# A change to a kernel

A Trainium2 kernel in raw Bass. Each change is traced through the code before it is run; then its result is given, and at the end why.

## The inputs

From the reference program:

~~~python
D_MODEL = 1024
BATCH = 1
SEQ = 256
DEPTH = 1
CHUNK = 64
RNN_WIDTH = 1024
RNN_BLOCKS = 16
RNN_BLOCK_DIM = RNN_WIDTH // RNN_BLOCKS
CONV_WIDTH = 4
LRU_C = 8.0
FOX_HEADS = 16
FOX_HEAD_DIM = 64
FOX_WIDTH = FOX_HEADS * FOX_HEAD_DIM
QUERY_BLOCK = 128
N_BRANCHES = 2
IN_COLS = 2 * RNN_WIDTH + 3 * FOX_WIDTH + FOX_HEADS + N_BRANCHES * D_MODEL
N_EXPERTS = 32
TOP_K = 4
D_FF = 1024
SWIGLU_LIMIT = 7.0
SWIGLU_ALPHA = 1.702
RMS_EPS = 1e-6
kernel_name = "hybrid_rglru_fox_moe_block"
_drawn_inputs = setup_inputs
def setup_inputs(seed: int = 0) -> dict:
    key = jax.random.key(seed)
    ks = jax.random.split(key, 24)
    f32 = jnp.float32
    nrm = lambda k, shape, scale: jax.random.normal(k, shape, f32) * scale
    u = jax.random.uniform(ks[9], (RNN_WIDTH,), f32, 0.9, 0.999)
    sig_l = u ** (1.0 / LRU_C)
    lru_lambda = jnp.log(sig_l) - jnp.log1p(-sig_l)
    return {
        "x": nrm(ks[0], (BATCH, SEQ, D_MODEL), 1.0),
        "g_mix": 1.0 + nrm(ks[1], (D_MODEL,), 0.02),
        "w_in": nrm(ks[2], (D_MODEL, IN_COLS), D_MODEL ** -0.5),
        "conv_w": nrm(ks[3], (CONV_WIDTH, RNN_WIDTH), CONV_WIDTH ** -0.5),
        "conv_b": nrm(ks[4], (RNN_WIDTH,), 0.01),
        "w_rg": nrm(ks[5], (RNN_BLOCKS, RNN_BLOCK_DIM, RNN_BLOCK_DIM), RNN_BLOCK_DIM ** -0.5),
        "b_rg": nrm(ks[6], (RNN_WIDTH,), 0.01),
        "w_ig": nrm(ks[7], (RNN_BLOCKS, RNN_BLOCK_DIM, RNN_BLOCK_DIM), RNN_BLOCK_DIM ** -0.5),
        "b_ig": nrm(ks[8], (RNN_WIDTH,), 0.01),
        "lru_lambda": lru_lambda,
        "b_f": 2.0 + nrm(ks[10], (FOX_HEADS,), 0.1),
        "w_lru_out": nrm(ks[11], (RNN_WIDTH, D_MODEL), RNN_WIDTH ** -0.5),
        "w_fox_out": nrm(ks[12], (FOX_WIDTH, D_MODEL), FOX_WIDTH ** -0.5),
        "w_o": nrm(ks[13], (D_MODEL, D_MODEL), D_MODEL ** -0.5),
        "g_ffn": 1.0 + nrm(ks[14], (D_MODEL,), 0.02),
        "w_router": nrm(ks[15], (D_MODEL, N_EXPERTS), D_MODEL ** -0.5),
        "b_router": nrm(ks[16], (N_EXPERTS,), 0.01),
        "w_gate_up": nrm(ks[17], (N_EXPERTS, D_MODEL, 2 * D_FF), D_MODEL ** -0.5),
        "b_gate_up": nrm(ks[18], (N_EXPERTS, 2 * D_FF), 0.01),
        "w_down": nrm(ks[19], (N_EXPERTS, D_FF, D_MODEL), D_FF ** -0.5),
        "b_down": nrm(ks[20], (N_EXPERTS, D_MODEL), 0.01),
        "g_final": 1.0 + nrm(ks[21], (D_MODEL,), 0.02),
    }
def setup_inputs(seed=0):
    import zlib
    import numpy as np
    out = dict(_drawn_inputs(seed))
    spreads = {}
    factors = {'b_rg': 26.616, 'b_ig': 25.74, 'b_gate_up': 8.0, 'b_down': 8.0, 'g_final': 20.972}
    for name, (base, spread) in spreads.items():
        noise = np.random.default_rng([zlib.crc32(name.encode()), seed]).standard_normal(out[name].shape)
        drawn = base * np.exp(spread * noise) if base else spread * noise
        out[name] = __import__('jax').numpy.asarray(drawn.astype(out[name].dtype))
    for name, factor in factors.items():
        out[name] = (out[name] * factor).astype(out[name].dtype)
    return out
~~~

## The kernel

This version passes the check below. Parts that the changes do not touch are left out, as marked.

~~~python
import math
from contextlib import ExitStack
import numpy as np
import concourse.bass as bass
from concourse import mybir
F32 = mybir.dt.float32
F32R = mybir.dt.float32r
I32 = mybir.dt.int32
ALU = mybir.AluOpType
ACT = mybir.ActivationFunctionType
AX = mybir.AxisListType
P = 128
S, D = 256, 1024
TT = S // P
KT = D // P
HEADS, HD = 16, 64
N_EXP, TOP_K, FF = 32, 4, 1024
CONV = 4
RMS_EPS = 1e-6
LRU_C = 8.0
LIMIT, ALPHA = 7.0, 1.702
MASKED = -1e30
BIG = 3.0e38
CC = 256
CHUNK = 2048
RING = 12
MIX_RING = 8
SLOTS = 64
ROUNDS = S // SLOTS
PAIRS = N_EXP // 2
GU_CHUNKS, DN_CHUNKS = KT, KT // 2
EXP_CHUNKS = GU_CHUNKS + DN_CHUNKS
assert EXP_CHUNKS == RING
C_LRU, C_K, C_Q, C_V, C_LG, C_GL, C_GF, C_WL, C_WF, C_WO = (4 * i for i in range(10))
MIX_CHUNKS = 40
W_IN_COL = {C_LRU: 0, C_K: 3072, C_Q: 2048, C_V: 4096, C_LG: 1024, C_GL: 5136, C_GF: 6160}
F_COL = 5120
assert MIX_CHUNKS % MIX_RING == 0
EXTRA = (0, 1, 2, 8, 9)
NVEC = 80
V_GMIX, V_CONVW, V_CONVB, V_BRG, V_BIG, V_LAM, V_GFFN = 0, 8, 40, 48, 56, 64, 72
def hybrid_block(nc, x, g_mix, w_in, conv_w, conv_b, w_rg, b_rg, w_ig, b_ig, lru_lambda, b_f,
# ... lines 43 to 45 left out
    with ctx:
        def sb(name, shape, dt=F32):
            return ctx.enter_context(nc.sbuf_tensor(name, shape, dt))
        def bank(name):
            return ctx.enter_context(nc.psum_tensor(name, [P, 512], F32))
        def sem(name):
            return ctx.enter_context(nc.semaphore(name))
        def alias(name, shape, dt, at):
            return nc.alloc_sbuf_tensor_at(name, shape, dt, offset=at)
        BUF = 4 * CHUNK
        PADDED = 4 * KT * (S + CONV - 1)
# ... lines 57 to 59 left out
        def take(n=BUF):
            at = where[0]
            where[0] += n
            return at
# ... lines 64 to 67 left out
        x_sb = alias("x_sb", [P, TT, D], F32, take())
# ... lines 69 to 74 left out
        XC = alias("XC", [P, KT, S], F32, xc_at)
        r_at, i_at = take(), take()
        R = alias("R", [P, KT, S], F32, r_at)
        I = alias("I", [P, KT, S], F32, i_at)
        y_hi = alias("y_hi", [P, KT, S], F32R, r_at)
        y_lo = alias("y_lo", [P, KT, S], F32R, i_at)
        LG = alias("LG", [P, KT, S], F32, take())
        q_at = take()
        Q = alias("Q", [P, KT, S], F32, q_at)
        k_at = take()
        K = alias("K", [P, KT, S], F32, k_at)
        v_at = take()
        V = alias("V", [P, TT, D], F32, v_at)
        gl_at = take()
        GL = alias("GL", [P, KT, S], F32, gl_at)
        GF = alias("GF", [P, KT, S], F32, lp_at)
        L = sb("L", [P, 2, 3 * P])
        PT = sb("PT", [P, 2, 3 * P])
        causal = sb("causal", [P, 3 * P])
        ident = sb("ident", [P, P])
        pick = sb("pick", [P, N_EXP + 2])
        rest_row = sb("rest_row", [P, 1])
        same_half = sb("same_half", [P, P])
        rows = sb("rows", [NVEC, P])
        vec = sb("vec", [P, NVEC])
        wf = sb("wf", [P, KT, HEADS])
        wr = sb("wr", [P, KT, N_EXP])
        neg8 = sb("neg8", [HEADS, HEADS])
        iota = sb("iota", [P, 2, SLOTS])
        stat = sb("stat", [P, 96])
        lam = sb("lam", [P, 5, KT])
        bf = sb("bf", [HEADS, 1])
        brt = sb("brt", [P, N_EXP])
        epsc = sb("epsc", [P, 1])
        flag = sb("flag", [1, 4])
        flag_i = sb("flag_i", [1, 1], I32)
        cumf = sb("cumf", [HEADS, S])
        def flat(t):
            return t[:, :, :].rearrange("p a b -> p (a b)")
        wrg_bd = flat(GL)[:, 0:1024].rearrange("p (j o) -> p j o", j=KT)
        wig_bd = flat(GL)[:, 1024:2048].rearrange("p (j o) -> p j o", j=KT)
        fz = flat(LG)[0:HEADS, 0:2048].rearrange("p (n s) -> p n s", n=8)
        hT32 = XC
        mult = flat(lru_pad)[:, 0:2048].rearrange("p (j s) -> p j s", j=KT)
        xs = flat(K).rearrange("p (t d) -> p t d", t=TT)
        a_sq = flat(GL)[:, 0:2048].rearrange("p (j s) -> p j s", j=KT)
        mg = XC
        tmp = GL[:, 0:2, :]
        h2 = alias("h2", [P, TT, D], F32, hh_at)
# ... lines 124 to 130 left out
        gffn_b = flat(LG)[:, 0:1024]
# ... lines 132 to 138 left out
        Y = mo[:, 512:1024]
# ... lines 140 to 146 left out
        EW = N_EXP + TOP_K
# ... lines 148 to 158 left out
        ps = [bank("s0"), bank("s1")]
        pt, po = bank("pt"), bank("po")
        ga, gb = bank("ga"), bank("gb")
        ob = [po, ga]
        acc = [[ps[0], ps[1]], [pt, po]]
        loaded = [sem(f"slot{i}_loaded") for i in range(RING)]
        extra_loaded = {c: sem(f"extra{c}_loaded") for c in EXTRA}
        x_loaded = [sem(f"x{t}_loaded") for t in range(TT)]
        rows_loaded, gatew_loaded, small_loaded, late_loaded, gfin_loaded = (
            sem(n) for n in ("rows_loaded", "gatew_loaded", "small_loaded", "late_loaded", "gfin_loaded"))
        ident_ready, pick_ready, causal_ready, neg8_ready, iota_ready, tri_ready, ones_ready, gatew_zeroed = (
            sem(n) for n in ("ident_ready", "pick_ready", "causal_ready", "neg8_ready", "iota_ready", "tri_ready", "ones_ready",
                             "gatew_zeroed"))
        gp_step, act_step, dve_step = sem("gp_step"), sem("act_step"), sem("dve_step")
        chunk_done = sem("chunk_done")
        hi_ready, lo_dve_ready, lo_pool_ready = sem("hi_ready"), sem("lo_dve_ready"), sem("lo_pool_ready")
        act_evac, dve_evac = sem("act_evac"), sem("dve_evac")
        hT32_ready, hT_hi_ready, hT_lo_ready = sem("hT32_ready"), sem("hT_hi_ready"), sem("hT_lo_ready")
# ... lines 177 to 186 left out
        f_psum, f_exp, cum_ready, s_psum, logits_ready, exp_ready, p_ready, pt_psum, pt_ready, o_psum, o_evac = (
            sem(n) for n in ("f_psum", "f_exp", "cum_ready", "s_psum", "logits_ready", "exp_ready", "p_ready", "pt_psum",
                             "pt_ready", "o_psum", "o_evac"))
        sumsq2, sumsq2_ready, rms2, rs2_ready, h2_scaled, bgu_part_ready, bgu_split, rest_row_ready, h2T_psum, h2T_ready, router_psum, neg_top, exp_top, mask_ready, pos_psum = (
            sem(n) for n in ("sumsq2", "sumsq2_ready", "rms2", "rs2_ready", "h2_scaled", "bgu_part_ready", "bgu_split", "rest_row_ready", "h2T_psum", "h2T_ready", "router_psum", "neg_top",
                             "exp_top", "mask_ready", "pos_psum"))
        h2_ready = [sem(f"h2_ready{t}") for t in range(TT)]
# ... lines 194 to 205 left out
        def mixer_chunk_src(c):
            g = c // 4 * 4
            if g in W_IN_COL:
                w, col = w_in, W_IN_COL[g] + (c - g) * CC
            else:
                w, col = {C_WL: w_lru_out, C_WF: w_fox_out, C_WO: w_o}[g], (c - g) * CC
            return w[:, col:col + CC].rearrange("(k p) n -> p k n", p=P)
        @block.sync
        def _(sp):
            for t in range(TT):
                sp.dma_start(x_sb[:, t, :], x[0, t * P:(t + 1) * P, :]).then_inc(x_loaded[t], 16)
            for src, r0 in ((g_mix, V_GMIX), (conv_b, V_CONVB), (b_rg, V_BRG), (b_ig, V_BIG), (lru_lambda, V_LAM), (g_ffn, V_GFFN)):
                sp.dma_start(rows[r0:r0 + KT, :], src.rearrange("(j p) -> j p", p=P)).then_inc(rows_loaded, 16)
            sp.dma_start(rows[8:40, :], conv_w.rearrange("w (j p) -> (w j) p", p=P)).then_inc(rows_loaded, 16)
            for c in range(MIX_CHUNKS):
                if c == 2:
                    sp.dma_start(wf[:, :, :], w_in[:, F_COL:F_COL + HEADS].rearrange("(k p) n -> p k n", p=P)).then_inc(small_loaded, 16)
                    sp.dma_start(bf[:, :], b_f.rearrange("(h a) -> h a", a=1)).then_inc(small_loaded, 16)
                    sp.dma_start(wr[:, :, :], w_router.rearrange("(k p) n -> p k n", p=P)).then_inc(small_loaded, 16)
                    sp.dma_start(brt[:, :], b_router.rearrange("(a n) -> a n", a=1).broadcast_to([P, N_EXP])).then_inc(small_loaded, 16)
                if c >= MIX_RING:
                    sp.wait_ge(lo_dve_ready, c - MIX_RING + 1)
                    sp.wait_ge(lo_pool_ready, c - MIX_RING + 1)
                sp.dma_start(ring[:, c % MIX_RING, :].rearrange("p (k n) -> p k n", k=KT),
                             mixer_chunk_src(c)).then_inc(loaded[c % MIX_RING], 16)
            def load_chunk(e, c, buf, loaded_sem):
                if c < GU_CHUNKS:
                    src = w_gate_up[bass.ds(e, 1), c * P:(c + 1) * P, :].rearrange("e p n -> p (e n)")
                else:
                    j = c - GU_CHUNKS
                    src = w_down[bass.ds(e, 1), 2 * j * P:2 * (j + 1) * P, :].rearrange("e (i p) n -> p (e i) n", p=P)
                    buf = buf.rearrange("p (i n) -> p i n", i=2)
                sp.dma_start(buf, src).then_inc(loaded_sem, 16)
            def ring_after_split(e, c):
                sp.wait_ge(lo_dve_ready, MIX_CHUNKS - MIX_RING + c + 1)
                sp.wait_ge(lo_pool_ready, MIX_CHUNKS - MIX_RING + c + 1)
                load_chunk(e, c, ring[:, c, :], loaded[c])
            def load_extra(c):
                load_chunk(0, c, extra[c][:, :], extra_loaded[c])
# ... lines 245 to 265 left out
            def load_expert(e, first, chunks=range(EXP_CHUNKS)):
                for c in chunks:
                    sp.wait_ge(chunk_done, first + (c - RING + 1))
                    load_chunk(e, c, ring[:, c, :], loaded[c])
# ... lines 270 to 284 left out
        def _(g):
            steps = [0]
            def link(ins):
                steps[0] += 1
                ins.then_inc(gp_step, 1)
                g.wait_ge(gp_step, steps[0])
# ... lines 291 to 300 left out
            for r0 in range(0, P, N_EXP):
# ... lines 302 to 305 left out
                else:
                    ins.then_inc(pick_ready, 1)
            link(g.memset(same_half[:, :], 0.0))
            for h in (0, SLOTS):
                g.memset(same_half[h:h + SLOTS, h:h + SLOTS], 1.0).then_inc(pick_ready, 1)
                g.wait_ge(pick_ready, 2 + h // SLOTS)
            link(g.memset(causal[:, :], 0.0))
            for k0 in (0, 2 * P):
                g.affine_select(out=causal[:, k0:k0 + P], in_=causal[:, k0:k0 + P], compare_op=ALU.is_ge, fill=MASKED,
                                base=0, pattern=[[-1, P]], channel_multiplier=1).then_inc(causal_ready, 1)
            link(g.memset(neg8[:, :], 0.0))
            g.affine_select(out=neg8[:, :], in_=neg8[:, :], compare_op=ALU.not_equal, fill=-math.sqrt(HD), base=0,
                            pattern=[[-1, HEADS]], channel_multiplier=1).then_inc(neg8_ready, 1)
            g.iota(iota[:, :, :], pattern=[[0, 2], [1, SLOTS]], base=0, channel_multiplier=0,
                   allow_small_or_imprecise_dtypes=True).then_inc(iota_ready, 1)
            def split_upper(c):
                g.wait_ge(hi_ready, c + 1)
                src = ring[:, c % MIX_RING, :].rearrange("p (k n) -> p k n", k=KT)
                g.tensor_tensor(w_lo[c % 2][:, KT // 2:, :], src[:, KT // 2:, :], w_hi[c % 2][:, KT // 2:, :].bitcast(F32),
                                ALU.subtract).then_inc(lo_pool_ready, 1)
            for c in range(30):
                split_upper(c)
            g.wait_ge(ylru_ready, 1)
            g.dma_start(gffn_b, g_ffn.rearrange("(a n) -> a n", a=1).broadcast_to([P, D])).then_inc(late_loaded, 16)
            g.dma_start(bdn, b_down[:, :]).then_inc(late_loaded, 16)
            g.wait_ge(o_hi_ready, 1)
            g.tensor_tensor(hT_lo[:, 0:6, :], Q[:, 0:6, :], hT_hi[:, 0:6, :].bitcast(F32), ALU.subtract).then_inc(o_lo_ready, 1)
            for c in range(30, 34):
                split_upper(c)
# ... lines 335 to 352 left out
        def _(act):
            steps = [0]
            def link(ins):
                steps[0] += 1
                ins.then_inc(act_step, 1)
                act.wait_ge(act_step, steps[0])
# ... lines 359 to 364 left out
            def evac(c):
                g, j = c // 4 * 4, c % 4
                act.wait_ge(chunk_done, c + 1)
                src = pj[c % 2][:, :].rearrange("p (a s) -> p a s", a=2)
                if g == C_V:
                    dst = V[:, :, j * CC:(j + 1) * CC]
                elif g == C_LRU:
                    dst = lru_pad[:, 2 * j:2 * j + 2, CONV - 1:]
                else:
                    dst = {C_K: K, C_Q: Q, C_LG: LG, C_GL: GL, C_GF: GF}[g][:, 2 * j:2 * j + 2, :]
                act.activation(dst, src, ACT.Identity).then_inc(act_evac, 1)
            def split(c):
                act.wait_ge(loaded[c % MIX_RING], 16 * (c // MIX_RING + 1))
                if c >= 2:
                    act.wait_ge(chunk_done, c - 1)
                act.activation(w_hi[c % 2][:, :, :], ring[:, c % MIX_RING, :].rearrange("p (k n) -> p k n", k=KT),
                               ACT.Identity).then_inc(hi_ready, 1)
            def after_chunk(c):
                if c + 2 < MIX_CHUNKS:
                    split(c + 2)
                if c < C_WL:
                    evac(c)
            split(0)
            for j in range(4):
                act.wait_ge(hT32_ready, 2 * j + 2)
                act.activation(hT_hi[:, 2 * j:2 * j + 2, :], hT32[:, 2 * j:2 * j + 2, :], ACT.Identity).then_inc(hT_hi_ready, 1)
            split(1)
            for c in range(4):
                after_chunk(c)
            act.wait_ge(f_psum, 1)
            act.wait_ge(small_loaded, 64)
            link(act.activation(fz[:, 0, :], ga[0:HEADS, 0:S], ACT.Identity, bias=bf[:, 0:1]))
            link(act.activation(fz[:, 1, :], fz[:, 0, :], ACT.Abs))
            act.activation(fz[:, 2, :], fz[:, 1, :], ACT.Exp, scale=-1.0).then_inc(f_exp, 1)
            act.wait_ge(lam_abs, 1)
            act.activation(lam[:, 1, :], lam[:, 0, :], ACT.Exp, scale=-1.0).then_inc(lam_exp, 1)
            for j in range(KT):
                after_chunk(C_K + j)
                act.wait_ge(gates_psum, j + 1)
                b = (ga, gb)[j % 2]
                act.activation(R[:, j, :], b[:, 0:S], ACT.Sigmoid, bias=vec[:, V_BRG + j:V_BRG + j + 1]).then_inc(ri_ready, 1)
                act.activation(I[:, j, :], b[:, S:2 * S], ACT.Sigmoid, bias=vec[:, V_BIG + j:V_BIG + j + 1]).then_inc(ri_ready, 1)
            act.wait_ge(loga_ready, KT)
            act.activation(mult, R[:, :, :], ACT.Tanh).then_inc(tanh_ready, 1)
# ... lines 409 to 476 left out
                def hg_copy(b):
                    act.wait_ge(gathered, b + 1)
                    act.activation(hg[:, 0:KT // 2, :, :], ga[:, :].rearrange("p (k i s) -> p k i s", i=2, s=SLOTS),
                                   ACT.Identity).then_inc(hg_ready, 1)
                def sigmoid_of(n):
                    act.wait_ge(gate_ready, n + 1)
                    act.activation(sig, gate, ACT.Sigmoid, scale=ALPHA).then_inc(sig_ready, 1)
                def moves_of(n):
                    act.wait_ge(act_transposed, n + 1)
                    act.activation(actT, ga[:, :].rearrange("p (j h s) -> p j h s", h=2, s=SLOTS), ACT.Identity).then_inc(actT_ready, 1)
                    act.wait_ge(chunk_done, n * EXP_CHUNKS + MIX_CHUNKS + EXP_CHUNKS)
                    act.activation(Y, gb[:, :], ACT.Identity).then_inc(y_ready, 1)
# ... lines 489 to 509 left out
            for t in range(TT):
# ... lines 511 to 515 left out
                act.activation(stat[:, 64 + t:65 + t], stat[:, 66 + t:67 + t], ACT.Sqrt, scale=1.0 / D,
                               bias=epsc[:, 0:1]).then_inc(rms3, 1)
        @block.vector
        def _(dve):
            v = nc.vector
            steps = [0]
            def link(ins):
                steps[0] += 1
                ins.then_inc(dve_step, 1)
                dve.wait_ge(dve_step, steps[0])
            v.memset(epsc[:, :], RMS_EPS).then_inc(eps_ready, 1)
            for i in range(4):
                v.memset(rest_row[i * N_EXP:(i + 1) * N_EXP, :], float(i % 2)).then_inc(rest_row_ready, 1)
            dve.wait_ge(x_loaded[1], 16)
            v.tensor_tensor_reduce(out=flat(XC)[:, 0:D], in0=x_sb[:, 1, :], in1=x_sb[:, 1, :], scale=1.0, scalar=0.0,
                                   op0=ALU.mult, op1=ALU.add, accum_out=stat[:, 1:2]).then_inc(sumsq_ready, 1)
            dve.wait_ge(rms_ready, 1)
            link(v.reciprocal(stat[:, 4:6], stat[:, 2:4]))
            for t in range(TT):
                v.tensor_scalar(xs[:, t, :], x_sb[:, t, :], stat[:, 4 + t:5 + t], None, ALU.mult).then_inc(xs_ready, 1)
            v.memset(lru_pad[:, :, 0:CONV - 1], 0.0).then_inc(pad_ready, 1)
            dve.wait_ge(vec_psum, 1)
            v.tensor_copy(vec[:, :], ga[:, 0:NVEC]).then_inc(vec_ready, 1)
            dve.wait_ge(vec_ready, 1)
            dve.wait_ge(sumsq_ready, TT)
            def split_lower(c):
                dve.wait_ge(hi_ready, c + 1)
                src = ring[:, c % MIX_RING, :].rearrange("p (k n) -> p k n", k=KT)
                v.tensor_tensor(w_lo[c % 2][:, 0:KT // 2, :], src[:, 0:KT // 2, :], w_hi[c % 2][:, 0:KT // 2, :].bitcast(F32),
                                ALU.subtract).then_inc(lo_dve_ready, 1)
            def hT_rest(j):
                dve.wait_ge(hT_hi_ready, j + 1)
                v.tensor_tensor(hT_lo[:, 2 * j:2 * j + 2, :], hT32[:, 2 * j:2 * j + 2, :],
                                hT_hi[:, 2 * j:2 * j + 2, :].bitcast(F32), ALU.subtract).then_inc(hT_lo_ready, 1)
            split_lower(0)
            for j in range(KT):
                dve.wait_ge(hT_psum, j // 2 + 1)
                v.tensor_scalar(hT32[:, j, :], (ps[0], ps[1], pt, po)[j // 2][:, S * (j % 2):S * (j % 2) + S],
                                vec[:, V_GMIX + j:V_GMIX + j + 1], None, ALU.mult).then_inc(hT32_ready, 1)
                if j in (3, 5, 7):
                    hT_rest(j // 2 - 1)
            hT_rest(3)
            split_lower(1)
            link(v.scalar_tensor_tensor(lam[:, 0, :], vec[:, V_LAM:V_LAM + KT], -1.0, vec[:, V_LAM:V_LAM + KT], ALU.mult, ALU.max))
            v.tensor_copy(lam[:, 1, :], lam[:, 0, :]).then_inc(lam_abs, 1)
            dve.wait_ge(small_loaded, 64)
            v.tensor_tensor(wr[:, :, :], wr[:, :, :], vec[:, V_GFFN:V_GFFN + KT].unsqueeze(2).broadcast_to([P, KT, N_EXP]),
                            ALU.mult).then_inc(wr_ready, 1)
            dve.wait_ge(pad_ready, 1)
            dve.wait_ge(f_psum, 1)
            for c in range(4):
                split_lower(c + 2)
# ... lines 568 to 585 left out
            def half_log1p(e, y, w, q):
                link(v.tensor_scalar(w, e, 2.0, None, ALU.add))
                link(v.reciprocal(w, w))
                link(v.tensor_tensor(y, e, w, ALU.mult))
                link(v.tensor_tensor(w, y, y, ALU.mult))
                link(v.tensor_scalar(q, w, 1.0 / 15.0, None, ALU.mult))
                for k in (13, 11, 9, 7, 5, 3):
                    link(v.scalar_tensor_tensor(q, q, 1.0 / k, w, ALU.add, ALU.mult))
                link(v.scalar_tensor_tensor(q, q, 1.0, y, ALU.add, ALU.mult))
# ... lines 595 to 599 left out
            dve.wait_ge(f_exp, 1)
            half_log1p(fz[:, 2, :], fz[:, 3, :], fz[:, 4, :], fz[:, 5, :])
            split_lower(7)
            link(v.tensor_scalar(fz[:, 3, :], fz[:, 0, :], 0.0, None, ALU.min))
            link(v.scalar_tensor_tensor(fz[:, 4, :], fz[:, 5, :], -2.0, fz[:, 3, :], ALU.mult, ALU.add))
            link(v.memset(fz[:, 6, :], 1.0))
            v.tensor_tensor_scan(cumf[:, :], fz[:, 6, :], fz[:, 4, :], 0.0, ALU.mult, ALU.add).then_inc(cum_ready, 1)
            for j in range(KT):
                if j >= 2:
                    split_lower(C_K + 2 + j)
                dve.wait_ge(ri_ready, 2 * j + 1)
                v.tensor_scalar(R[:, j, :], R[:, j, :], lam[:, 0, j:j + 1], None, ALU.mult).then_inc(loga_ready, 1)
            dve.wait_ge(cum_ready, 1)
            def merge_lru(c):
                dve.wait_ge(gl_ready, 1)
                dve.wait_ge(chunk_done, C_WL + c + 1)
                v.tensor_tensor(mg[:, 2 * c:2 * c + 2, :], pj[c % 2][:, :].rearrange("p (a s) -> p a s", a=2),
                                GL[:, 2 * c:2 * c + 2, :], ALU.mult).then_inc(dve_evac, 1)
# ... lines 618 to 679 left out
            for c in range(4):
# ... lines 681 to 688 left out
                v.tensor_tensor(y_lo[:, 2 * c:2 * c + 2, :], mg[:, 2 * c:2 * c + 2, :],
                                y_hi[:, 2 * c:2 * c + 2, :].bitcast(F32), ALU.subtract).then_inc(m_lo_ready, 1)
                split_lower(C_WF + c + 2)
            for c in range(4):
# ... lines 693 to 695 left out
                v.tensor_tensor(x_sb[:, :, c * CC:(c + 1) * CC], x_sb[:, :, c * CC:(c + 1) * CC],
                                pj[c % 2][:, :].rearrange("p (a s) -> p a s", a=2), ALU.add).then_inc(dve_evac, 1)
            link(v.memset(lg[:, :, 0:TOP_K], BIG))
            link(v.memset(comb[:, :, N_EXP:], 0.0))
            link(v.memset(pos[:, :, :], -1.0))
            dve.wait_ge(sumsq2, 8)
            v.tensor_reduce(stat[:, 20:22], stat[:, 48:56].rearrange("p (t c) -> p t c", t=TT), AX.X, ALU.add).then_inc(sumsq2_ready, 1)
            dve.wait_ge(rms2, 1)
            v.reciprocal(stat[:, 26:28], stat[:, 22:24]).then_inc(rs2_ready, 1)
            dve.wait_ge(rs2_ready, 1)
            dve.wait_ge(late_loaded, 96)
            v.scalar_tensor_tensor(h2[:, 1, :], x_sb[:, 1, :], stat[:, 27:28], gffn_b, ALU.mult, ALU.mult).then_inc(h2_ready[1], 1)
            dve.wait_ge(router_psum, 1)
            for t in range(TT):
                link(v.scalar_tensor_tensor(lg[:, t, TOP_K:], ga[:, t * N_EXP:(t + 1) * N_EXP], stat[:, 26 + t:27 + t],
                                            brt[:, :], ALU.mult, ALU.add))
            for t in range(TT):
                link(v.max(top8[:, t, :], lg[:, t, :]))
            v.tensor_scalar(stat[:, 30:32], top8[:, :, TOP_K], -1.0, None, ALU.mult).then_inc(neg_top, 1)
            for t in range(TT):
                link(v.match_replace(rep[:, t, :], top8[:, t, :], lg[:, t, :], -BIG))
            v.tensor_tensor(msk, rep[:, :, TOP_K:], lg[:, :, TOP_K:], ALU.not_equal).then_inc(mask_ready, 1)
            dve.wait_ge(mask_ready, 1)
            dve.wait_ge(pos_psum, 1)
            link(v.scalar_tensor_tensor(pos[:, :, 0:N_EXP], ga[:, 256:256 + TT * N_EXP].rearrange("p (t e) -> p t e", t=TT),
                                        1.0, msk, ALU.add, ALU.mult))
            link(v.tensor_scalar(pos[:, :, 0:N_EXP], pos[:, :, 0:N_EXP], -1.0, None, ALU.add))
            def combine_weights():
                dve.wait_ge(exp_top, TT)
                link(v.tensor_tensor(expw, expw, msk, ALU.mult))
                link(v.reduce_sum(stat[:, 32:34], expw, AX.X))
                link(v.reciprocal(stat[:, 34:36], stat[:, 32:34]))
                v.tensor_tensor(comb[:, :, 0:N_EXP], expw, stat[:, 34:36].unsqueeze(2).broadcast_to([P, TT, N_EXP]),
                                ALU.mult).then_inc(comb_ready, 1)
                dve.wait_ge(comb_ready, 1)
            def find_overflow():
                dve.wait_ge(maxT_psum, 1)
                link(v.reduce_max(flag[0:1, 0:1], po[0:1, 0:P], AX.X))
                link(v.tensor_scalar(flag[0:1, 1:2], flag[0:1, 0:1], float(SLOTS) - 0.5, None, ALU.is_gt))
                v.tensor_copy(flag_i[0:1, 0:1], flag[0:1, 1:2]).then_inc(flag_ready, 1)
            def build_sel(e):
                v.tensor_tensor(sel, iota[:, :, :].rearrange("p a s -> p (a s)").unsqueeze(1).unsqueeze(1).broadcast_to([P, TT, 2, P])
                                , pos[:, :, bass.ds(e, 2)].unsqueeze(3).broadcast_to([P, TT, 2, P]),
                                ALU.is_equal).then_inc(sel_ready, 1)
            def weigh_sel(e):
                v.tensor_tensor(selW, sel, comb[:, :, bass.ds(e, 2)].unsqueeze(3).broadcast_to([P, TT, 2, P]),
                                ALU.mult).then_inc(sel_ready, 1)
            def build_onehot(e):
                v.tensor_tensor(onehot[:, :, :], pick[:, bass.ds(e, 2)].unsqueeze(2).broadcast_to([P, 2, P]),
                                same_half[:, :].unsqueeze(1).broadcast_to([P, 2, P]), ALU.mult).then_inc(onehot_ready, 1)
# ... lines 746 to 748 left out
                def glu_of(n):
                    c0 = n * 2
                    dve.wait_ge(chunk_done, n * EXP_CHUNKS + MIX_CHUNKS + GU_CHUNKS)
                    v.tensor_scalar(gate, pj[0][:, :], LIMIT, None, ALU.min).then_inc(gate_ready, 1)
                    v.tensor_scalar(up, pj[1][:, :], LIMIT, -LIMIT, ALU.min, ALU.max).then_inc(moe_step, 1)
                    dve.wait_ge(gate_ready, n + 1)
                    dve.wait_ge(sig_ready, n + 1)
                    v.tensor_tensor(glu, gate, sig, ALU.mult).then_inc(moe_step, 1)
                    dve.wait_ge(moe_step, c0 + 2)
                    v.scalar_tensor_tensor(prod, up, 1.0, glu, ALU.add, ALU.mult).then_inc(act_ready, 1)
                def hg_copy(b):
                    dve.wait_ge(gathered, b + 1)
                    v.tensor_copy(hg[:, KT // 2:, :, :], gb[:, :].rearrange("p (k i s) -> p k i s", i=2, s=SLOTS)).then_inc(hg_ready, 1)
# ... lines 762 to 811 left out
        def _(pe):
# ... lines 813 to 824 left out
            def free_pj(c):
                if c - 2 >= C_WL:
                    pe.wait_ge(dve_evac, c - 1 - C_WL)
                elif c >= 2:
                    pe.wait_ge(act_evac, c - 1)
            def chunk(c):
                g = c // 4 * 4
                b = c % 2
                a_hi, a_lo = (y_hi, y_lo) if g in (C_WL, C_WO) else (hT_hi, hT_lo)
                pe.wait_ge(hi_ready, c + 1)
                pe.wait_ge(lo_dve_ready, c + 1)
                pe.wait_ge(lo_pool_ready, c + 1)
                free_pj(c)
                for a in range(2):
                    for k in range(KT):
                        if c == 0 and a == 0 and k % 2 == 0:
                            pe.wait_ge(hT_lo_ready, k // 2 + 1)
                        if c == C_WO and a == 0 and k % 2 == 0:
                            pe.wait_ge(m_hi_ready, k // 2 + 1)
                            pe.wait_ge(m_lo_ready, k // 2 + 1)
                        for n, (w, x_) in enumerate(((w_hi, a_hi), (w_hi, a_lo), (w_lo, a_hi))):
                            if g in (C_V, C_WO):
                                lhs, rhs = x_[:, k, a * P:(a + 1) * P], w[b][:, k, :]
                            else:
                                lhs, rhs = w[b][:, k, a * P:(a + 1) * P], x_[:, k, :]
                            last = mm(pj[b][:, a * S:(a + 1) * S], lhs, rhs, start=(k == 0 and n == 0),
                                      stop=(k == KT - 1 and n == 2))
                last.then_inc(chunk_done, 1)
            chunk(0)
            pe.wait_ge(hT32_ready, KT)
            pe.wait_ge(vec_ready, 1)
            pe.wait_ge(small_loaded, 64)
            for k in range(KT):
                last = mm(ga[0:HEADS, 0:S], wf[:, k, :], hT32[:, k, :], start=(k == 0), stop=(k == KT - 1))
            last.then_inc(f_psum, 1)
            for c in range(1, C_K):
                chunk(c)
            for j in range(KT):
                chunk(C_K + j)
                if j == 0:
# ... lines 865 to 871 left out
                mm(b[:, 0:S], wrg_bd[:, j, :], XC[:, j, :], start=True, stop=True)
                mm(b[:, S:2 * S], wig_bd[:, j, :], XC[:, j, :], start=True, stop=True).then_inc(gates_psum, 1)
            for s in range(HEADS + 2):
                if s < HEADS:
                    if s == 0:
                        pe.wait_ge(cum_ready, 1)
                        pe.wait_ge(neg8_ready, 1)
                    if s % 4 == 0:
                        pe.wait_ge(act_evac, C_Q + s // 4 + 1)
                    if s >= 2:
                        pe.wait_ge(logits_ready, s - 1)
                    j, r0 = s // 2, HD * (s % 2)
                    for q, (c0, n) in enumerate(((0, P), (P, 2 * P))):
                        mm(ps[s % 2][:, c0:c0 + n], Q[r0:r0 + HD, j, q * P:(q + 1) * P], K[r0:r0 + HD, j, 0:n],
                           start=True, stop=False)
                        last = mm(ps[s % 2][:, c0:c0 + n], neg8[:, s:s + 1].broadcast_to([HEADS, P]), cumf[:, 0:n],
                                  start=False, stop=True)
                    last.then_inc(s_psum, 1)
                if C_V + s == C_WL:
                    pe.wait_ge(y_hi_ready, 1)
                    pe.wait_ge(y_lo_ready, 1)
                chunk(C_V + s)
                if 1 <= s <= HEADS:
# ... lines 895 to 897 left out
                    for b in range(3):
                        last = nc.tensor.transpose(pt[:, b * P:(b + 1) * P], L[:, (s - 1) % 2, b * P:(b + 1) * P], ident[:, :])
                    last.then_inc(pt_psum, 1)
                if s >= 2:
                    h = s - 2
# ... lines 903 to 921 left out
            def x2_transpose(c):
                pe.wait_ge(dve_evac, C_WO - C_WL + c + 1)
                for j in range(2):
                    for t in range(TT):
                        last = nc.tensor.transpose(acc[c // 2][c % 2][:, j * S + t * P:j * S + (t + 1) * P],
                                                   x_sb[:, t, (2 * c + j) * P:(2 * c + j + 1) * P], ident[:, :])
                last.then_inc(h2T_psum, 1)
            def route(c, t):
                for k in (2 * c, 2 * c + 1):
                    last = mm(ga[:, t * N_EXP:(t + 1) * N_EXP], h2T[:, k, t * P:(t + 1) * P], wr[:, k, :], start=(k == 0),
                              stop=(k == KT - 1))
                return last
# ... lines 934 to 949 left out
            def transpose_combine():
                pe.wait_ge(comb_ready, 1)
                for t in range(TT):
                    last = nc.tensor.transpose(pt[0:N_EXP, t * P:(t + 1) * P], comb[:, t, 0:N_EXP], ident[:, :])
                last.then_inc(combT_psum, 1)
                pe.wait_ge(maxp_ready, 1)
                nc.tensor.transpose(po[0:1, 0:P], stat[:, 36:37], ident[:, :]).then_inc(maxT_psum, 1)
            def open_sums():
                pe.wait_ge(combT_ready, 1)
                pe.wait_ge(flag_ready, 1)
                for t in range(TT):
                    for h in range(2):
                        mm(acc[t][h][:, :], combT[:, t * P:(t + 1) * P], bdn[:, h * 512:(h + 1) * 512], start=True, stop=True,
                           skip_group_check=True)
            def expert_round(b0, n0, t0, first=False):
                def gather():
                    for k in range(KT):
                        for t in range(TT):
                            last = mm((ga, gb)[k // 4][:, k % 4 * P:(k % 4 + 1) * P], h2[:, t, k * P:(k + 1) * P],
                                      sel[:, t, :, 0:SLOTS], start=(t == 0), stop=(t == TT - 1))
                    last.then_inc(gathered, 1)
                def chunk_here(n, c, peeled):
                    if peeled and c in EXTRA:
                        pe.wait_ge(extra_loaded[c], 16)
                        return extra[c]
                    uses = MIX_CHUNKS // MIX_RING if c < MIX_RING else 0
                    pe.wait_ge(loaded[c], n * 16 + 16 * (uses + (c not in EXTRA)))
                    return ring[:, c, :]
                def gate_up(n, i, peeled=False):
                    for b in range(2):
                        mm(pj[b][:, :], onehot[:, i, :], bgu[:, b * 512:(b + 1) * 512], start=True, stop=False)
                    for c in range(GU_CHUNKS):
                        w = chunk_here(n, c, peeled)
                        for q in range(4):
                            h = SLOTS * (q % 2)
                            last = mm(pj[q // 2][h:h + SLOTS, :], hg[:, c, i, :], w[:, q * 512:(q + 1) * 512],
                                      start=False, stop=(c == GU_CHUNKS - 1))
                        last.then_inc(chunk_done, 1)
                def down(n, peeled=False):
                    pe.wait_ge(act_ready, n + 1)
                    for j in range(4):
                        last = nc.tensor.transpose(ga[:, j * P:(j + 1) * P], prod[:, j * P:(j + 1) * P], ident[:, :])
                    last.then_inc(act_transposed, 1)
                    pe.wait_ge(actT_ready, n + 1)
                    for c in range(DN_CHUNKS):
                        w = chunk_here(n, GU_CHUNKS + c, peeled)
                        for a in range(2):
                            f = 2 * c + a
                            for q in range(2):
                                h = SLOTS * q
                                last = mm(gb[h:h + SLOTS, :], actT[:, f % 4, f // 4, :],
                                          w[:, a * D + q * 512:a * D + (q + 1) * 512], start=(f == 0), stop=(f == KT - 1))
                        last.then_inc(chunk_done, 1)
                def scatter(n, i):
                    pe.wait_ge(y_ready, n + 1)
                    for t in range(TT):
                        for q in range(2):
                            h = SLOTS * q
                            last = mm(acc[t][q][:, :], selWT[h:h + SLOTS, i, t * P:(t + 1) * P], Y[h:h + SLOTS, :],
                                      start=False, stop=True, skip_group_check=True)
                        last.then_inc(scattered, 1)
                pe.wait_ge(sel_ready, b0 * 2 + 1)
                if first:
                    for t in range(TT):
                        pe.wait_ge(h2_ready[t], 1)
                gather()
                if first:
                    transpose_combine()
                    pe.wait_ge(bgu_split, 1)
                def pair(p, peeled=False):
                    n, b = p * 2 + n0, p + b0
                    pe.wait_ge(hg_ready, b * 2 + 2)
                    pe.wait_ge(onehot_ready, b + 1)
                    gate_up(n, 0, peeled)
                    if peeled:
                        open_sums()
                    pe.wait_ge(sel_ready, b * 2 + 2)
                    for i in range(2):
                        for t in range(TT):
                            last = nc.tensor.transpose(gb[:, (i * TT + t) * P:(i * TT + t + 1) * P], selW[:, t, i, :], ident[:, :])
                    last.then_inc(selw_transposed, 1)
                    pe.wait_ge(selwt_ready, p + t0 + 1)
                    down(n, peeled)
                    scatter(n, 0)
                    gate_up(n + 1, 1)
                    pe.wait_ge(sel_ready, b * 2 + 3)
                    gather()
                    pe.wait_ge(hg_ready, b * 2 + 4)
# ... lines 1038 to 1049 left out
_INS = ["x", "g_mix", "w_in", "conv_w", "conv_b", "w_rg", "b_rg", "w_ig", "b_ig", "lru_lambda", "b_f", "w_lru_out",
        "w_fox_out", "w_o", "g_ffn", "w_router", "b_router", "w_gate_up", "b_gate_up", "w_down", "b_down", "g_final"]
def kernel(**inputs):
# ... lines 1053 to 1056 left out
    for name in _INS:
        a = np.ascontiguousarray(inputs[name])
        arrays[f"in_{name}"] = a
        args.append(nc.dram_tensor(f"in_{name}", a.shape, mybir.dt.from_np(a.dtype), kind="ExternalInput").ap())
    out = nc.dram_tensor("out_0", inputs["x"].shape, F32, kind="ExternalOutput").ap()
# ... lines 1062 to 1065 left out
~~~

## The check

Each version is built for the chip and then run in the instruction-level simulator with its race detector on. The run must end, and the outputs must be finite and agree with the reference within bounds. A version can fail by a data race, a semaphore race, a deadlock, NaN or inf, wrong values, a read of memory that it has not written, or a refusal by the build. The simulator fills memory that was never written with NaN and refuses most reads of bytes that still belong to an earlier tile.

## Change 1, to the kernel above

~~~diff
--- before.py
+++ after.py
@@ -14,6 +14,7 @@
 TT = S // P
 KT = D // P
 HEADS, HD = 16, 64
+F_REST, F_ROWS = 96, 112
 N_EXP, TOP_K, FF = 32, 4, 1024
 CONV = 4
 RMS_EPS = 1e-6
@@ -78,7 +79,8 @@
         I = alias("I", [P, KT, S], F32, i_at)
         y_hi = alias("y_hi", [P, KT, S], F32R, r_at)
         y_lo = alias("y_lo", [P, KT, S], F32R, i_at)
-        LG = alias("LG", [P, KT, S], F32, take())
+        lg_at = take()
+        LG = alias("LG", [P, KT, S], F32, lg_at)
         q_at = take()
         Q = alias("Q", [P, KT, S], F32, q_at)
         k_at = take()
@@ -97,23 +99,26 @@
         same_half = sb("same_half", [P, P])
         rows = sb("rows", [NVEC, P])
         vec = sb("vec", [P, NVEC])
-        wf = sb("wf", [P, KT, HEADS])
         wr = sb("wr", [P, KT, N_EXP])
-        neg8 = sb("neg8", [HEADS, HEADS])
+        neg8 = sb("neg8", [F_ROWS, HEADS])
+        neg8_r = sb("neg8_r", [F_ROWS, HEADS], F32R)
         iota = sb("iota", [P, 2, SLOTS])
         stat = sb("stat", [P, 96])
         lam = sb("lam", [P, 5, KT])
-        bf = sb("bf", [HEADS, 1])
+        bf = sb("bf", [F_ROWS, 1])
         brt = sb("brt", [P, N_EXP])
         epsc = sb("epsc", [P, 1])
         flag = sb("flag", [1, 4])
         flag_i = sb("flag_i", [1, 1], I32)
-        cumf = sb("cumf", [HEADS, S])
+        cumf_r = sb("cumf_r", [F_ROWS, S], F32R)
         def flat(t):
             return t[:, :, :].rearrange("p a b -> p (a b)")
         wrg_bd = flat(GL)[:, 0:1024].rearrange("p (j o) -> p j o", j=KT)
         wig_bd = flat(GL)[:, 1024:2048].rearrange("p (j o) -> p j o", j=KT)
-        fz = flat(LG)[0:HEADS, 0:2048].rearrange("p (n s) -> p n s", n=8)
+        wf = flat(V)[:, 0:KT * F_ROWS].rearrange("p (k n) -> p k n", k=KT)
+        fz = flat(LG)[0:F_ROWS, 0:2048].rearrange("p (n s) -> p n s", n=8)
+        cumf = fz[:, 7, :]
+        cumf_part = alias("cumf_part", [F_ROWS, S], F32R, lg_at + 5 * 4 * S)
         hT32 = XC
         mult = flat(lru_pad)[:, 0:2048].rearrange("p (j s) -> p j s", j=KT)
         xs = flat(K).rearrange("p (t d) -> p t d", t=TT)
@@ -166,8 +171,8 @@
         x_loaded = [sem(f"x{t}_loaded") for t in range(TT)]
         rows_loaded, gatew_loaded, small_loaded, late_loaded, gfin_loaded = (
             sem(n) for n in ("rows_loaded", "gatew_loaded", "small_loaded", "late_loaded", "gfin_loaded"))
-        ident_ready, pick_ready, causal_ready, neg8_ready, iota_ready, tri_ready, ones_ready, gatew_zeroed = (
-            sem(n) for n in ("ident_ready", "pick_ready", "causal_ready", "neg8_ready", "iota_ready", "tri_ready", "ones_ready",
+        ident_ready, pick_ready, causal_ready, neg8_ready, iota_ready, f_zeroed, tri_ready, ones_ready, gatew_zeroed = (
+            sem(n) for n in ("ident_ready", "pick_ready", "causal_ready", "neg8_ready", "iota_ready", "f_zeroed", "tri_ready", "ones_ready",
                              "gatew_zeroed"))
         gp_step, act_step, dve_step = sem("gp_step"), sem("act_step"), sem("dve_step")
         chunk_done = sem("chunk_done")
@@ -219,8 +224,10 @@
             sp.dma_start(rows[8:40, :], conv_w.rearrange("w (j p) -> (w j) p", p=P)).then_inc(rows_loaded, 16)
             for c in range(MIX_CHUNKS):
                 if c == 2:
-                    sp.dma_start(wf[:, :, :], w_in[:, F_COL:F_COL + HEADS].rearrange("(k p) n -> p k n", p=P)).then_inc(small_loaded, 16)
-                    sp.dma_start(bf[:, :], b_f.rearrange("(h a) -> h a", a=1)).then_inc(small_loaded, 16)
+                    sp.wait_ge(f_zeroed, 2)
+                    for r0 in (0, F_REST):
+                        sp.dma_start(wf[:, :, r0:r0 + HEADS], w_in[:, F_COL:F_COL + HEADS].rearrange("(k p) n -> p k n", p=P)).then_inc(small_loaded, 16)
+                        sp.dma_start(bf[r0:r0 + HEADS, :], b_f.rearrange("(h a) -> h a", a=1)).then_inc(small_loaded, 16)
                     sp.dma_start(wr[:, :, :], w_router.rearrange("(k p) n -> p k n", p=P)).then_inc(small_loaded, 16)
                     sp.dma_start(brt[:, :], b_router.rearrange("(a n) -> a n", a=1).broadcast_to([P, N_EXP])).then_inc(small_loaded, 16)
                 if c >= MIX_RING:
@@ -314,7 +321,9 @@
                 g.affine_select(out=causal[:, k0:k0 + P], in_=causal[:, k0:k0 + P], compare_op=ALU.is_ge, fill=MASKED,
                                 base=0, pattern=[[-1, P]], channel_multiplier=1).then_inc(causal_ready, 1)
             link(g.memset(neg8[:, :], 0.0))
-            g.affine_select(out=neg8[:, :], in_=neg8[:, :], compare_op=ALU.not_equal, fill=-math.sqrt(HD), base=0,
+            link(g.affine_select(out=neg8[:, :], in_=neg8[:, :], compare_op=ALU.not_equal, fill=-math.sqrt(HD), base=0,
+                                 pattern=[[-1, HEADS]], channel_multiplier=1))
+            g.affine_select(out=neg8[:, :], in_=neg8[:, :], compare_op=ALU.not_equal, fill=-math.sqrt(HD), base=-F_REST,
                             pattern=[[-1, HEADS]], channel_multiplier=1).then_inc(neg8_ready, 1)
             g.iota(iota[:, :, :], pattern=[[0, 2], [1, SLOTS]], base=0, channel_multiplier=0,
                    allow_small_or_imprecise_dtypes=True).then_inc(iota_ready, 1)
@@ -392,8 +401,8 @@
             for c in range(4):
                 after_chunk(c)
             act.wait_ge(f_psum, 1)
-            act.wait_ge(small_loaded, 64)
-            link(act.activation(fz[:, 0, :], ga[0:HEADS, 0:S], ACT.Identity, bias=bf[:, 0:1]))
+            act.wait_ge(small_loaded, 96)
+            link(act.activation(fz[:, 0, :], ga[0:F_ROWS, 0:S], ACT.Identity, bias=bf[:, 0:1]))
             link(act.activation(fz[:, 1, :], fz[:, 0, :], ACT.Abs))
             act.activation(fz[:, 2, :], fz[:, 1, :], ACT.Exp, scale=-1.0).then_inc(f_exp, 1)
             act.wait_ge(lam_abs, 1)
@@ -524,8 +533,11 @@
                 ins.then_inc(dve_step, 1)
                 dve.wait_ge(dve_step, steps[0])
             v.memset(epsc[:, :], RMS_EPS).then_inc(eps_ready, 1)
+            v.memset(wf[:, :, HEADS:F_REST], 0.0).then_inc(f_zeroed, 1)
+            v.memset(bf[:, :], 0.0).then_inc(f_zeroed, 1)
             for i in range(4):
                 v.memset(rest_row[i * N_EXP:(i + 1) * N_EXP, :], float(i % 2)).then_inc(rest_row_ready, 1)
+            dve.wait_ge(rest_row_ready, 4)
             dve.wait_ge(x_loaded[1], 16)
             v.tensor_tensor_reduce(out=flat(XC)[:, 0:D], in0=x_sb[:, 1, :], in1=x_sb[:, 1, :], scale=1.0, scalar=0.0,
                                    op0=ALU.mult, op1=ALU.add, accum_out=stat[:, 1:2]).then_inc(sumsq_ready, 1)
@@ -558,7 +570,7 @@
             split_lower(1)
             link(v.scalar_tensor_tensor(lam[:, 0, :], vec[:, V_LAM:V_LAM + KT], -1.0, vec[:, V_LAM:V_LAM + KT], ALU.mult, ALU.max))
             v.tensor_copy(lam[:, 1, :], lam[:, 0, :]).then_inc(lam_abs, 1)
-            dve.wait_ge(small_loaded, 64)
+            dve.wait_ge(small_loaded, 96)
             v.tensor_tensor(wr[:, :, :], wr[:, :, :], vec[:, V_GFFN:V_GFFN + KT].unsqueeze(2).broadcast_to([P, KT, N_EXP]),
                             ALU.mult).then_inc(wr_ready, 1)
             dve.wait_ge(pad_ready, 1)
@@ -603,7 +615,11 @@
             link(v.tensor_scalar(fz[:, 3, :], fz[:, 0, :], 0.0, None, ALU.min))
             link(v.scalar_tensor_tensor(fz[:, 4, :], fz[:, 5, :], -2.0, fz[:, 3, :], ALU.mult, ALU.add))
             link(v.memset(fz[:, 6, :], 1.0))
-            v.tensor_tensor_scan(cumf[:, :], fz[:, 6, :], fz[:, 4, :], 0.0, ALU.mult, ALU.add).then_inc(cum_ready, 1)
+            link(v.tensor_tensor_scan(cumf, fz[:, 6, :], fz[:, 4, :], 0.0, ALU.mult, ALU.add))
+            link(v.tensor_scalar(cumf_part[:, :], cumf, rest_row[0:F_ROWS, 0:1], None, ALU.mult))
+            dve.wait_ge(neg8_ready, 1)
+            link(v.tensor_copy(neg8_r[:, :], neg8[:, :]))
+            v.tensor_tensor(cumf_r[:, :], cumf, cumf_part[:, :].bitcast(F32), ALU.subtract).then_inc(cum_ready, 1)
             for j in range(KT):
                 if j >= 2:
                     split_lower(C_K + 2 + j)
@@ -703,8 +719,6 @@
             dve.wait_ge(rms2, 1)
             v.reciprocal(stat[:, 26:28], stat[:, 22:24]).then_inc(rs2_ready, 1)
             dve.wait_ge(rs2_ready, 1)
-            dve.wait_ge(late_loaded, 96)
-            v.scalar_tensor_tensor(h2[:, 1, :], x_sb[:, 1, :], stat[:, 27:28], gffn_b, ALU.mult, ALU.mult).then_inc(h2_ready[1], 1)
             dve.wait_ge(router_psum, 1)
             for t in range(TT):
                 link(v.scalar_tensor_tensor(lg[:, t, TOP_K:], ga[:, t * N_EXP:(t + 1) * N_EXP], stat[:, 26 + t:27 + t],
@@ -716,6 +730,8 @@
                 link(v.match_replace(rep[:, t, :], top8[:, t, :], lg[:, t, :], -BIG))
             v.tensor_tensor(msk, rep[:, :, TOP_K:], lg[:, :, TOP_K:], ALU.not_equal).then_inc(mask_ready, 1)
             dve.wait_ge(mask_ready, 1)
+            dve.wait_ge(late_loaded, 96)
+            v.scalar_tensor_tensor(h2[:, 1, :], x_sb[:, 1, :], stat[:, 27:28], gffn_b, ALU.mult, ALU.mult).then_inc(h2_ready[1], 1)
             dve.wait_ge(pos_psum, 1)
             link(v.scalar_tensor_tensor(pos[:, :, 0:N_EXP], ga[:, 256:256 + TT * N_EXP].rearrange("p (t e) -> p t e", t=TT),
                                         1.0, msk, ALU.add, ALU.mult))
@@ -853,9 +869,9 @@
             chunk(0)
             pe.wait_ge(hT32_ready, KT)
             pe.wait_ge(vec_ready, 1)
-            pe.wait_ge(small_loaded, 64)
+            pe.wait_ge(small_loaded, 96)
             for k in range(KT):
-                last = mm(ga[0:HEADS, 0:S], wf[:, k, :], hT32[:, k, :], start=(k == 0), stop=(k == KT - 1))
+                last = mm(ga[0:F_ROWS, 0:S], wf[:, k, :], hT32[:, k, :], start=(k == 0), stop=(k == KT - 1))
             last.then_inc(f_psum, 1)
             for c in range(1, C_K):
                 chunk(c)
@@ -875,7 +891,6 @@
                 if s < HEADS:
                     if s == 0:
                         pe.wait_ge(cum_ready, 1)
-                        pe.wait_ge(neg8_ready, 1)
                     if s % 4 == 0:
                         pe.wait_ge(act_evac, C_Q + s // 4 + 1)
                     if s >= 2:
@@ -884,7 +899,7 @@
                     for q, (c0, n) in enumerate(((0, P), (P, 2 * P))):
                         mm(ps[s % 2][:, c0:c0 + n], Q[r0:r0 + HD, j, q * P:(q + 1) * P], K[r0:r0 + HD, j, 0:n],
                            start=True, stop=False)
-                        last = mm(ps[s % 2][:, c0:c0 + n], neg8[:, s:s + 1].broadcast_to([HEADS, P]), cumf[:, 0:n],
+                        last = mm(ps[s % 2][:, c0:c0 + n], neg8_r[:, s:s + 1].broadcast_to([F_ROWS, P]), cumf_r[:, 0:n],
                                   start=False, stop=True)
                     last.then_inc(s_psum, 1)
                 if C_V + s == C_WL:
@@ -1021,13 +1036,13 @@
                     pe.wait_ge(hg_ready, b * 2 + 2)
                     pe.wait_ge(onehot_ready, b + 1)
                     gate_up(n, 0, peeled)
-                    if peeled:
-                        open_sums()
                     pe.wait_ge(sel_ready, b * 2 + 2)
                     for i in range(2):
                         for t in range(TT):
                             last = nc.tensor.transpose(gb[:, (i * TT + t) * P:(i * TT + t + 1) * P], selW[:, t, i, :], ident[:, :])
                     last.then_inc(selw_transposed, 1)
+                    if peeled:
+                        open_sums()
                     pe.wait_ge(selwt_ready, p + t0 + 1)
                     down(n, peeled)
                     scatter(n, 0)
~~~

### Trace

1. The diff hunk by hunk.
 - Constants `F_REST, F_ROWS = 96, 112`.
 - `lg_at` names LG's address.
 - `wf` leaves its own tensor for a view of V; `neg8` and `bf` grow to 112 rows; `neg8_r` and `cumf_r` (F32R) are new; `cumf` becomes `fz[:, 7, :]`; `cumf_part` is an F32R alias on LG at `5 * 4 * S`; `fz` spans 112 rows.
 - Semaphore `f_zeroed` is added.
 - SP waits `f_zeroed` 2 and loads wf and bf twice.
 - GpSimd writes a second diagonal in neg8.
 - ACT waits `small_loaded` 96 and reads `ga[0:F_ROWS, 0:S]`.
 - DVE gains two memsets, a `rest_row_ready` wait, wait 96, and the cumf split.
 - DVE's `h2[:, 1, :]` product moves below the mask.
 - PE waits 96, forms 112 gate rows, drops its neg8 wait and uses F32R operands in the logits.
 - PE's `open_sums()` moves below the selW transposes.

2. Count of `small_loaded`. In the loop `for r0 in (0, F_REST)` two DMAs run per trip, so four, then wr and brt: six times 16 is 96. The three printed waits, on ACT, DVE and PE, all read 96. No intermediate value is trusted, which the Trainium skill's DMA page demands when several DMAs share a semaphore.

3. Does every byte of wf have a writer before the f matmul? Each k has 112 columns: DMA gives 0..15 and 96..111, `v.memset(wf[:, :, HEADS:F_REST], 0.0)` gives 16..95. PE waits only on small_loaded, but the DMAs issue after `sp.wait_ge(f_zeroed, 2)`, so both memsets precede 96. bf is memset on all 112 rows and then overwritten at 0..15 and 96..111 after the same wait. Covered.

4. Could SP deadlock at c == 2? The two memsets stand directly behind the epsc memset, before any printed DVE wait. SP has already issued x, rows and chunks 0 and 1. No cycle.

5. wf inside V: 8*112 = 896 floats of 2048. V is written by `evac` for c = 12..15, which waits `chunk_done` 13 or more; PE issues the f matmuls after chunk(0), and matmuls complete in program order, so chunk 12 finishes after wf was read. The last reader is thus ahead of the first overwrite. Early scratch use of V's bytes could only be in lines left out; nothing printed touches V before chunk 12.

6. The f matmul: lhs `wf[:, k, :]` is [128,112], rhs [128,256], output 112 partitions by 256 fp32 = 1 KiB of bank ga, one group opened by start at k = 0. ACT reads those 112 rows after `f_psum`. vec_ready orders DVE's earlier read of ga. The operand shapes are legal.

7. fz spans LG rows 0..111, eight slots of 1024 bytes. `half_log1p` uses slots 2 to 5, every step linked. cumf_part lies on slot 5. Is slot 5 still needed? Its last reader is the product `fz[:, 5, :], -2.0`, which is linked before the memset, the scan and the cumf_part write. cumf is slot 7, written by a linked scan. Offset 5120 + 1024 stays within 8192.

8. Values of the split. rest_row holds `float(i % 2)` per 32 partitions: 0 for 0..31, 1 for 32..63, 0 for 64..95, 1 for 96..127. Rows 0..15: cumf_part = 0, so cumf_r = cumf rounded to F32R. Rows 96..111: cumf_part = rounded cumf, so cumf_r is the remainder. Both row sets hold the same head because wf and bf were loaded identically. Rows 16..95 are the running sum of log sigmoid(0), about -0.69 per step, finite to about -177.

9. neg8. Memset zero, then p - col = 0 is filled with -8, linked, then p - 96 - col = 0 is filled with -8. The first select leaves rows 96.. unchanged, since p - col there is at least 81. Column s thus has -8 at rows s and 96 + s, zero elsewhere, and the product is -8*(hi + lo). The value -8 is exact under rounding. Zero times the finite middle rows gives zero.

10. Orders around the split. rest_row is read after `dve.wait_ge(rest_row_ready, 4)`. neg8 is read after neg8_ready, whose increment is on the final select. neg8_r is linked before the last subtract, whose completion raises cum_ready; PE waits cum_ready 1 at s = 0. So the removed PE wait on neg8 is carried by DVE. GpSimd raises neg8_ready before its split_upper loop, so DVE is not held in a cycle by printed code.

11. Is slot 7 overwritten early now that cumf lives in LG? `evac` for LG starts at chunk 16, s = 4; PE passed cum_ready at s = 0, and all DVE reads of cumf end by that increment. Closed by `pe.wait_ge(cum_ready, 1)`.

12. The F32R logits term: 112 contraction rows starting at partition 0, 128 stationary columns at step 0, moving 128 and 256 columns, output at partition 0 of ps. It accumulates in the group the fp32 Q·K matmul opened; PSUM holds fp32 either way. Both F32R operands have F32R-typed writers, the DVE copy and subtract, just as w_lo has. Is the step-0 F32R stationary legal? The Trainium skill does not say; no printed rule forbids it. `mm` itself is in lines left out. DVE's two-input subtract has both inputs at partition 0, so the quadrant hazard is absent.

13. h2's second half. The waits moved with it: late_loaded 96 precedes it, and rs2_ready was waited earlier for `stat[:, 27:28]`. Does router_psum need h2_ready? `route` reads h2T, made from x_sb by x2_transpose, so no printed cycle. PE still waits `h2_ready[t]` before gather. DVE's writes in between go to lg, top8, rep, msk and `stat[:, 30:32]`; the placement of the first four is in lines left out, and x_sb stays live for the residual.

14. open_sums after the transposes. Its waits combT_ready and flag_ready now follow `sel_ready` 2 and the transposes. flag_ready previously came before selw_transposed could rise, so it needs nothing from those transposes; open_sums raises no semaphore, so sel_ready cannot hang on it. The transposes go to gb, while open_sums writes s0, s1, pt and po. gb was drained, as `hg_ready, b * 2 + 2` was waited. The start=True matmuls still precede `scatter`, and combT's source pt was evacuated per combT_ready, po read per flag_ready. The selWT evacuation can now overlap reads of combT and bdn; their addresses are in lines left out.

15. Space: wf frees 512 bytes per partition, neg8_r adds 64, cumf_r replaces cumf at the same 1024. The sum shrinks. One more semaphore is small.

16. Weighing: no printed line yields a fault. The riskiest new access is cumf and cumf_part inside LG, closed by `pe.wait_ge(cum_ready, 1)` ahead of chunk 16. The remaining doubt lies in F32R broadcast legality and hidden aliases of V, selWT and the routing scratch. A pass is forecast.

Verdict before the run: it passes the check (chance of passing: 80 in 100).

### Result

The version passed the check.

## Why change 1 passed

A near version failed with a data race:

~~~text
PsumBankConflict: PSUM bank conflict (core 0): PE WRITE(s1) and the earlier PE WRITE(s1) both use PSUM bank 3, partitions 0-31, and nothing orders them: the earlier instruction is PE instruction #670 and engine PE is only synchronized with PE instructions through #565. PSUM collision: two Tensor Engine matmuls from different row tiles (stationary operands at SBUF partitions 64 and 0, tiling mode 64x128) write the same PSUM bank quadrant (partitions 0-127 and 0-127) without ordering. The PE array runs different row tiles of one tiling mode concurrently; on trn2 this is NRT error 1004 (PSUM_COLLISION) at 4 or more fp32 columns per matmul and silently wrong sums at 1-2 columns.
[cut]
~~~

From that version to this one:

~~~diff
--- before.py
+++ after.py
@@ -15,5 +15,5 @@
 KT = D // P
 HEADS, HD = 16, 64
-F_REST, F_ROWS = 32, 48
+F_REST, F_ROWS = 96, 112
 N_EXP, TOP_K, FF = 32, 4, 1024
 CONV = 4
@@ -100,5 +100,4 @@
         rows = sb("rows", [NVEC, P])
         vec = sb("vec", [P, NVEC])
-        wf = sb("wf", [P, KT, F_ROWS])
         wr = sb("wr", [P, KT, N_EXP])
         neg8 = sb("neg8", [F_ROWS, HEADS])
@@ -117,4 +116,5 @@
         wrg_bd = flat(GL)[:, 0:1024].rearrange("p (j o) -> p j o", j=KT)
         wig_bd = flat(GL)[:, 1024:2048].rearrange("p (j o) -> p j o", j=KT)
+        wf = flat(V)[:, 0:KT * F_ROWS].rearrange("p (k n) -> p k n", k=KT)
         fz = flat(LG)[0:F_ROWS, 0:2048].rearrange("p (n s) -> p n s", n=8)
         cumf = fz[:, 7, :]
~~~

The change could most easily break in the logits loop. For odd `s`, `r0` is 64, so `Q[r0:r0 + HD, ...]` is a 64-row stationary at partition 64. It writes `ps[1]`, the bank `s1`. Directly after it, in the same accumulation group, comes `neg8_r[:, s:s + 1].broadcast_to([F_ROWS, P])`, a stationary at partition 0.

The near version had `F_REST, F_ROWS = 32, 48`. Forty-eight rows fit a 64-row tile at partition 0. That is the same tiling mode as Q·K at partition 64, but another row tile. Its message reports this: stationaries "at SBUF partitions 64 and 0, tiling mode 64x128", both writing `s1`. The message as printed numbers only the earlier of the two, #670 (#565 is the last one synchronized with). The `neg8_r` matmul is the only one into `s1` whose row count the diff changes, so it is one of the pair, and the Q·K matmul next to it fits the other.

The rule comes from the message and from the Trainium skill's PSUM page: two matmuls from different row tiles of one tiling mode may not write one bank quadrant unordered.

`F_REST, F_ROWS = 96, 112` keeps it right. A 112-row contraction does not fit a 64-row tile, so it likely takes the full 128 rows and never shares a mode with the 64-row Q·K. The original 16-row `neg8` was likely protected in the same way, by a 32-row tile. Even heads start at partition 0 in both matmuls.

The trace in hindsight. The forecast was right, but the trace did not examine the deciding risk. Step 12 notes "112 contraction rows starting at partition 0" and the shared group, yet does not set that against Q·K at `r0` = 64 in bank `s1`. Step 16 names `cumf` inside LG as the riskiest access instead. Steps 5, 13 and 14 lean partly on left-out lines. The pass settles for the simulator the step-0 F32R stationary of step 12 and the alias doubts over V, selWT and the routing scratch; no chip run is shown.

To carry over. When a change alters the contraction row count of a matmul that accumulates into a bank also written by matmuls at another start partition, work out each one's row tile and tiling mode. Two row tiles of one mode on one bank quadrant, with nothing ordering them, collide even though both sit on the TensorE queue.
